# A change to a kernel

A Trainium2 kernel in Tile. Each change is traced through the code before it is run; then its result is given, and at the end why.

## The inputs

From the reference program:

~~~python
D_MODEL = 1024
BATCH = 1
SEQ = 256
DEPTH = 2
HEAD_DIM = 64
N_ATTN_HEADS = 8
N_KV_GROUPS = 2
GQA_RATIO = N_ATTN_HEADS // N_KV_GROUPS
ATTN_WIDTH = N_ATTN_HEADS * HEAD_DIM
N_MLP_GROUPS = 8
MLP_WIDTH = N_MLP_GROUPS * HEAD_DIM
MIX_WIDTH = ATTN_WIDTH + MLP_WIDTH
KV_WIDTH = N_KV_GROUPS * HEAD_DIM
N_BRANCH = 3
GATE_WIDTH = N_ATTN_HEADS * N_BRANCH
IN_SIZES = [ATTN_WIDTH] + [KV_WIDTH] * 6 + [GATE_WIDTH, MLP_WIDTH, MLP_WIDTH]
IN_WIDTH = ATTN_WIDTH + 6 * KV_WIDTH + GATE_WIDTH + 2 * MLP_WIDTH
ROT_DIM = HEAD_DIM // 4
ROPE_THETA = 500000.0
CMP_LEN = 32
CMP_STRIDE = 16
CMP_HIDDEN = 256
SEL_LEN = 64
N_SELECT = 16
WINDOW = 512
Q_BLOCK = 128
CHUNK = 128
D_FF = 2816
CONV_WIDTH = 3
PLE_DIM = 256
NORM_EPS = 1e-6
NEG = -1e30
FORCED = 1e9
kernel_name = "hybrid_nsa_gmlp_convffn_trunk"
_drawn_inputs = setup_inputs
def setup_inputs(seed: int = 0) -> dict:
    key = jax.random.key(seed)
    ks = jax.random.split(key, 32)
    L = DEPTH
    def nrm(k, shape, scale):
        return jax.random.normal(k, shape, dtype=jnp.float32) * scale
    def gain(k, shape):
        return 1.0 + nrm(k, shape, 0.05)
    return {
        "x": nrm(ks[0], (BATCH, SEQ, D_MODEL), 1.0),
        "p": nrm(ks[1], (DEPTH, BATCH, SEQ, PLE_DIM), 1.0),
        "pre_mix_g": gain(ks[2], (L, D_MODEL)),
        "w_in": nrm(ks[3], (L, D_MODEL, IN_WIDTH), D_MODEL ** -0.5),
        "cmp_pe": nrm(ks[4], (L, 2, CMP_LEN, HEAD_DIM), 0.1),
        "cmp_w1": nrm(ks[5], (L, 2, CMP_LEN * HEAD_DIM, CMP_HIDDEN), (CMP_LEN * HEAD_DIM) ** -0.5),
        "cmp_b1": nrm(ks[6], (L, 2, CMP_HIDDEN), 0.02),
        "cmp_w2": nrm(ks[7], (L, 2, CMP_HIDDEN, HEAD_DIM), CMP_HIDDEN ** -0.5),
        "cmp_b2": nrm(ks[8], (L, 2, HEAD_DIM), 0.02),
        "gmlp_ln_g": gain(ks[9], (L, MLP_WIDTH)),
        "gmlp_ln_b": nrm(ks[10], (L, MLP_WIDTH), 0.02),
        "gmlp_ws": nrm(ks[11], (L, N_MLP_GROUPS, CHUNK, CHUNK), 0.5 * CHUNK ** -0.5),
        "gmlp_bs": 1.0 + nrm(ks[12], (L, N_MLP_GROUPS, CHUNK), 0.1),
        "attn_out_g": gain(ks[13], (L, ATTN_WIDTH)),
        "mlp_out_g": gain(ks[14], (L, MLP_WIDTH)),
        "w_o": nrm(ks[15], (L, MIX_WIDTH, D_MODEL), MIX_WIDTH ** -0.5),
        "post_mix_g": gain(ks[16], (L, D_MODEL)),
        "pre_ffn_g": gain(ks[17], (L, D_MODEL)),
        "w_up": nrm(ks[18], (L, D_MODEL, 2 * D_FF), D_MODEL ** -0.5),
        "conv_w": nrm(ks[19], (L, CONV_WIDTH, 2 * D_FF), CONV_WIDTH ** -0.5),
        "conv_b": nrm(ks[20], (L, 2 * D_FF), 0.02),
        "w_down": nrm(ks[21], (L, D_FF, D_MODEL), D_FF ** -0.5),
        "post_ffn_g": gain(ks[22], (L, D_MODEL)),
        "ple_norm_g": gain(ks[23], (L, D_MODEL)),
        "w_ple_gate": nrm(ks[24], (L, D_MODEL, D_MODEL), D_MODEL ** -0.5),
        "w_ple_proj": nrm(ks[25], (L, PLE_DIM, D_MODEL), PLE_DIM ** -0.5),
    }
def setup_inputs(seed=0):
    import zlib
    import numpy as np
    out = dict(_drawn_inputs(seed))
    spreads = {}
    factors = {'cmp_b1': 3.416, 'gmlp_ln_g': 5.071, 'gmlp_ln_b': 23.874, 'ple_norm_g': 7.337}
    for name, (base, spread) in spreads.items():
        noise = np.random.default_rng([zlib.crc32(name.encode()), seed]).standard_normal(out[name].shape)
        drawn = base * np.exp(spread * noise) if base else spread * noise
        out[name] = __import__('jax').numpy.asarray(drawn.astype(out[name].dtype))
    for name, factor in factors.items():
        out[name] = (out[name] * factor).astype(out[name].dtype)
    return out
~~~

## The kernel

This version passes the check below.

~~~python
from contextlib import ExitStack
import numpy as np
import concourse.bass as bass
import concourse.tile as tile
from concourse import mybir
from concourse._compat import with_exitstack
F32 = mybir.dt.float32
F32R = mybir.dt.float32r
BF = mybir.dt.bfloat16
AF = mybir.ActivationFunctionType
ALU = mybir.AluOpType
P = 128
L = 2
S = 256
D = 1024
NF = 22
EPS = 1e-6
NEG = -1e30
QCOLS = [h * 64 + d for j in range(4) for h in (j, j + 4) for d in range(64)]
HEADS = [h for j in range(4) for h in (j, j + 4)]
GCOLS = [h * 3 + b for b in range(3) for h in HEADS]
C_KV = list(range(512, 768)) + list(range(768, 896)) + list(range(1024, 1152))
C_Q = QCOLS
C_V = list(range(896, 1024)) + list(range(1152, 1280)) + [1280 + c for c in GCOLS]
C_U = list(range(1304, 1816))
C_G = list(range(1816, 2328))
PAR = {}
_o = 0
for _n, _w in (("bs", 8), ("pe", 32), ("b1", 4), ("conv_w", 132), ("conv_b", 44), ("w2", 256), ("b2", 128)):
    PAR[_n] = (_o, _w)
    _o += _w
NPAR = _o
ROW = {}
_o = 0
for _n, _w in (("pre_mix", 1024), ("ln_g", 512), ("ln_b", 512), ("mlp_out", 512), ("attn_out", 512),
               ("post_mix", 1024), ("pre_ffn", 1024), ("post_ffn", 1024), ("ple", 1024)):
    ROW[_n] = (_o, _w)
    _o += _w
NROW = _o
CST = {}
_o = 0
for _n, _w in (("cos", 32), ("sin", 32), ("ccos", 16), ("csin", 16), ("mask", 256), ("cmask", 32),
               ("cones", 32), ("blk", 8), ("fold", 128), ("ident", 128)):
    CST[_n] = (_o, _w)
    _o += _w
NCST = _o
CHUNKS = []
CHUNKS += [(k, 2048) for k in (("KV", 0), ("KV", 1), ("Q", 0), ("Q", 1), ("G", 0), ("G", 1), ("w1", 0, 0), ("w1", 0, 1),
                               ("U", 0), ("U", 1), ("w1", 1, 0), ("w1", 1, 1))]
CHUNKS += [(("V", 0), 1120), (("V", 1), 1120)]
CHUNKS += [(("wo", i), 2048) for i in (2, 3, 0, 1)]
CHUNKS += [(("proj",), 2048)]
LAG = 7
TAIL = 3
FFN = []
_d = 0
for _f in range(NF):
    FFN.append(("up", _f))
    if _f >= LAG and (_f - LAG) % 2 == 1 and _d < 11 - TAIL:
        FFN.append(("down", _d))
        _d += 1
FFN += [("down", i) for i in range(_d, 11)]
CHUNKS += [(k, 2048) for k in FFN]
CHUNKS += [(("gate", n, i), 2048) for n in range(2) for i in range(2)]
NCH = len(CHUNKS)
CIDX = {c[0]: i for i, c in enumerate(CHUNKS)}
COFF = []
_o = 0
for _l in range(L):
    for _k, _w in CHUNKS:
        COFF.append(_o)
        _o += P * _w
WTOT = _o
HL_BUFS = 5
RAW_BUFS = 3
M_BUFS = 16
G_BUFS = 6
QX = (7, 7)
NUP = 0
XA = 3
TK = (0, 0, 0)
FINE = False
AX = (5, 1)
EL, TL, VL = 1, 2, 3
EV = 4
FL = [1.0] * 20
@with_exitstack
def tile_trunk(ctx: ExitStack, tc: tile.TileContext, x, pT, wst, par, rows, wsT, cst, out):
    nc = tc.nc
    E = ctx.enter_context
    keep = E(tc.tile_pool(name="keep", bufs=1))
    rawp = E(tc.tile_pool(name="rawp", bufs=RAW_BUFS))
    hlp = E(tc.tile_pool(name="hlp", bufs=HL_BUFS))
    parp = E(tc.tile_pool(name="parp", bufs=2))
    mp = E(tc.tile_pool(name="mp", bufs=M_BUFS))
    gp = E(tc.tile_pool(name="gp", bufs=G_BUFS))
    x0p = E(tc.tile_pool(name="x0p", bufs=1))
    kp = E(tc.tile_pool(name="kp", bufs=1))
    x1p = E(tc.tile_pool(name="x1p", bufs=1))
    sm = E(tc.tile_pool(name="sm", bufs=16))
    psp = E(tc.tile_pool(name="psp", bufs=8, space=bass.MemoryType.PSUM))
    E(tc.manual_schedule())
    cnt = [0]
    def nm(s):
        cnt[0] += 1
        return f"{s}_{cnt[0]}"
    def m(cols=512, dt=F32):
        return mp.tile([P, cols], dt, tag="m", name=nm("m"))
    def grow():
        return gp.tile([P, 512], F32, tag="g", name=nm("g"))
    def ps():
        return psp.tile([P, 512], F32, tag="ps", name=nm("ps"))
    def small(c=1):
        return sm.tile([P, c], F32, tag=f"s{c}", name=nm("s"), bufs={1: 16, 2: 16, 6: 2, 8: 6}.get(c, 4 if c < 48 else 2))
    raws, hls = {}, {}
    st = {"dma": 0, "split": 0, "col": 0, "fine": False, "old": 0, "tick": 0}
    finished = set()
    pend = []
    NT = L * NCH
    def emit_dma(parts=1):
        i = st["dma"]
        if i >= NT:
            return
        w = CHUNKS[i % NCH][1]
        r = rawp.tile([P, 2048], F32, tag="raw", name=nm("raw"))
        src = wst[COFF[i]:COFF[i] + P * w].rearrange("(p c) -> p c", p=P)
        for j in range(parts):
            a, b = j * w // parts, (j + 1) * w // parts
            nc.sync.dma_start(r[:, a:b], src[:, a:b])
        raws[i] = r
        st["dma"] += 1
    def split_high():
        i = st["split"]
        w = CHUNKS[i % NCH][1]
        a = st["col"]
        if a == 0:
            hls[i] = hlp.tile([P, 2, 2048], F32R, tag="hl", name=nm("hl"))
        b = a + (512 if st["fine"] else 1024)
        if b + 256 > w:
            b = w
        nc.scalar.activation(hls[i][:, 0, a:b], raws[i][:, a:b], AF.Copy)
        pend.append((i, a, b, b == w))
        st["col"] = b
        if b == w:
            st["col"] = 0
            st["split"] += 1
    def split_low():
        i, a, b, last = pend.pop(0)
        r, t = raws[i], hls[i]
        nc.vector.tensor_tensor(t[:, 1, a:b], r[:, a:b], t[:, 0, a:b].bitcast(F32), op=ALU.subtract)
        if last:
            raws.pop(i)
            emit_dma()
    def can_split():
        return st["split"] < NT and st["split"] - st["old"] < HL_BUFS
    def tick():
        st["tick"] += 1
        if st["fine"] or st["tick"] % 2 == 0:
            if pend:
                split_low()
            if can_split():
                split_high()
    def wget(l, key):
        i = l * NCH + CIDX[key]
        while st["split"] <= i:
            assert can_split(), (key, st)
            split_high()
        while pend and pend[0][0] <= i:
            split_low()
        return hls[i]
    def wdone(l, *keys):
        for key in keys:
            finished.add(l * NCH + CIDX[key])
        while st["old"] in finished:
            hls.pop(st["old"])
            st["old"] += 1
    h = keep.tile([P, 2, D], F32, name="h")
    cs = keep.tile([P, NCST], F32, name="cs")
    nc.sync.dma_start(h[:, 0], x[0:P, :])
    nc.sync.dma_start(cs, cst)
    def load_par(l):
        pt = parp.tile([P, NPAR], F32, tag="par", name=nm("par"))
        nc.sync.dma_start(pt, par[l])
        return pt
    def load_row(l, name):
        o, w = ROW[name]
        g = [grow() for _ in range(w // 512)]
        for i, v in enumerate(g):
            nc.sync.dma_start(v, rows[l, o + i * 512:o + (i + 1) * 512].partition_broadcast(P))
        return g
    g_in = load_row(0, "pre_mix")
    emit_dma(4)
    nc.sync.dma_start(h[:, 1], x[P:2 * P, :])
    for _ in range(RAW_BUFS - 1):
        emit_dma()
    pt = load_par(0)
    def C(n):
        o, w = CST[n]
        return cs[:, o:o + w]
    ident = C("ident")
    nhalf = keep.tile([P, 1], F32, name="nhalf")
    nc.vector.memset(nhalf, -0.5)
    junk = keep.tile([P, 512], BF, name="junk")
    sc = keep.tile([P, 2, 128], F32, name="sc")
    def new_x0():
        return x0p.tile([P, 2, 8, S], F32R, tag="x0", name=nm("X0"))
    X0 = new_x0()
    def load_ws(l):
        ws = [grow(), grow()]
        for i in range(2):
            nc.sync.dma_start(ws[i], wsT[l, :, i * 512:(i + 1) * 512])
            v = ws[i].rearrange("p (g t) -> p g t", g=4)
            nc.gpsimd.affine_select(v, v, pattern=[[0, 4], [1, P]], compare_op=ALU.is_ge, fill=0.0,
                                    base=0, channel_multiplier=-1)
        return ws
    def square_mean(src, acc):
        nc.scalar.activation(junk, src, AF.Square, scale=1.0 / 32, accum_out=acc)
    def rstd_of(ss, n):
        v = small()
        if n == 2:
            nc.vector.tensor_scalar(v, ss[:, 0:1], ss[:, 1:2], EPS, op0=ALU.add, op1=ALU.add)
        else:
            nc.vector.tensor_scalar(v, ss[:, 0:1], 2.0, EPS, op0=ALU.mult, op1=ALU.add)
        r = small()
        nc.gpsimd.tensor_tensor(r, v, nhalf, op=ALU.pow)
        return r
    def xpose(src, X, k0, t):
        b = ps()
        for c in range(4):
            nc.tensor.transpose(b[:, c * P:(c + 1) * P], src[:, c * P:(c + 1) * P], ident)
        bv = b.rearrange("p (k t) -> p k t", k=4)
        hi = X[:, 0, k0:k0 + 4, t * P:(t + 1) * P]
        nc.scalar.activation(hi, bv, AF.Copy)
        nc.vector.tensor_tensor(X[:, 1, k0:k0 + 4, t * P:(t + 1) * P], bv, hi.bitcast(F32), op=ALU.subtract)
    def mm3(o, X, k, t, w, start, stop):
        xh = X[:, 0, k, t * P:(t + 1) * P]
        xl = X[:, 1, k, t * P:(t + 1) * P]
        nc.tensor.matmul(o, xh, w[0], start=start, stop=False)
        nc.tensor.matmul(o, xh, w[1], start=False, stop=False)
        nc.tensor.matmul(o, xl, w[0], start=False, stop=stop)
    def norm_stat(t):
        ss = small(2)
        for n in range(2):
            square_mean(h[:, t, n * 512:(n + 1) * 512], ss[:, n:n + 1])
        return rstd_of(ss, 2)
    def gained(t, g):
        y = [m(), m()]
        for n in range(2):
            nc.vector.tensor_tensor(y[n], h[:, t, n * 512:(n + 1) * 512], g[n], op=ALU.mult)
        return y
    def xpose2(y, X, t):
        for n in range(2):
            xpose(y[n], X, 4 * n, t)
    def post_update(t, banks, gb):
        ss = small(2)
        tmp = [m(), m()]
        for n in range(2):
            square_mean(banks[n], ss[:, n:n + 1])
            nc.vector.tensor_tensor(tmp[n], banks[n], gb[n], op=ALU.mult)
        r = rstd_of(ss, 2)
        for n in range(2):
            hv = h[:, t, n * 512:(n + 1) * 512]
            nc.vector.scalar_tensor_tensor(hv, tmp[n], r, hv, op0=ALU.mult, op1=ALU.add)
    def rope(v, n, cos, sin, p=P):
        ab = m()[:p, :n * 32].rearrange("p (s n d) -> p s n d", s=2, n=n)
        a, b = ab[:, 0], ab[:, 1]
        nc.vector.tensor_tensor(a, v[:, :, 0:16], cos.unsqueeze(1).to_broadcast([p, n, 16]), op=ALU.mult)
        nc.vector.tensor_tensor(b[:, :, 0:8], v[:, :, 8:16], sin[:, 0:8].unsqueeze(1).to_broadcast([p, n, 8]),
                                op=ALU.mult)
        nc.vector.tensor_tensor(b[:, :, 8:16], v[:, :, 0:8], sin[:, 8:16].unsqueeze(1).to_broadcast([p, n, 8]),
                                op=ALU.mult)
        nc.vector.tensor_tensor(v[:, :, 0:16], a, b, op=ALU.add)
    def trans(o, ap):
        k = ap.shape[0]
        nc.tensor.transpose(o, ap, ident[:k, :k])
    def G(n):
        o, w = PAR[n]
        return pt[:, o:o + w]
    xpose2(gained(0, g_in), X0, 0)
    rs = [norm_stat(0), None]
    y_in = gained(1, g_in)
    rs[1] = norm_stat(1)
    for l in range(L):
        early = x1p.tile([P, 4, 1024], F32, tag="x1", name=nm("early"))
        kT = kp.tile([P, 2, 2, 528], F32R, tag="kt", name=nm("kT"))
        F = early[:, 0].rearrange("p (c t) -> p c t", c=4)
        def win(key, t, done, w=512, hooks={}):
            box = []
            def unit(k):
                if k == 0:
                    box.append(ps())
                W = wget(l, (key, k // 4))
                c0 = (k % 4) * w
                mm3(box[0][:, :w], X0, k, t, (W[:, 0, c0:c0 + w], W[:, 1, c0:c0 + w]), k == 0, k == 7)
                if k % 4 == 3 and t == 1:
                    wdone(l, (key, k // 4))
                if k == 7:
                    done(box.pop())
                if k in hooks:
                    hooks[k]()
            return [(w / 800.0, lambda k=k: unit(k)) for k in range(8)]
        todo = []
        due = [0.0, 0.0]
        def run(units, ticks=True):
            for c, u in units:
                u()
                due[1] += c if ticks else 0.0
                while due[1] >= 0.64:
                    due[1] -= 0.64
                    tick()
        def fill(c):
            due[0] += c
            while todo and due[0] > 0:
                due[0] -= todo[0][0]
                run([todo.pop(0)])
            due[0] = min(due[0], 0.0)
        def drain():
            fill(1e6)
            due[0] = 0.0
        def d4(z):
            return z.rearrange("p (n s d) -> p n s d", n=8, s=2)
        def heads_evac(z, t, o, n0):
            v = d4(z)
            nc.scalar.activation(v[:, :, 0, :], o.rearrange("p (n d) -> p n d", n=8), AF.Copy, scale=rs[t])
            rope(v[:, n0:, 0, :], 8 - n0, C("cos")[:, t * 16:(t + 1) * 16], C("sin")[:, t * 16:(t + 1) * 16])
            nc.vector.tensor_copy(v[:, :, 1, :], v[:, :, 0, :])
        def k_trans(t, z):
            b = ps()
            for c in range(4):
                trans(b[:, c * P:(c + 1) * P], z[:, c * P:(c + 1) * P])
            b2 = ps()
            for gi in range(2):
                for i, br in enumerate((0, 1) if t == 0 else (1, 0)):
                    c = 4 + br * 2 + gi
                    trans(b2[:, (gi * 2 + i) * P:(gi * 2 + i + 1) * P], z[:, c * P:(c + 1) * P])
            bv = b.rearrange("p (c t) -> p c t", c=4)
            nc.scalar.activation(F[0:64, :, t * P:(t + 1) * P], bv[0:64], AF.Copy)
            if t == 0:
                nc.scalar.activation(F[64:128, :, 0:127], bv[64:128, :, 1:128], AF.Copy)
            else:
                nc.scalar.activation(F[64:128, :, 127:255], bv[64:128], AF.Copy)
            o0 = 256 if t == 0 else 0
            b2v = b2.rearrange("p (g c) -> p g c", g=2)
            hi = kT[:, 0, :, o0:o0 + 256]
            nc.scalar.activation(hi, b2v, AF.Copy)
            nc.vector.tensor_tensor(kT[:, 1, :, o0:o0 + 256], b2v, hi.bitcast(F32), op=ALU.subtract)
        q2 = [None, None]
        def q_trans(t, z):
            q2[t] = [m(512, F32R), m(512, F32R)]
            bs = [ps(), ps()]
            for i in range(8):
                trans(bs[i // 4][:, (i % 4) * P:(i % 4 + 1) * P], z[:, i * P:(i + 1) * P])
            for half in range(2):
                qv = q2[t][half]
                nc.scalar.activation(qv, bs[half], AF.Copy)
                nc.vector.tensor_tensor(qv[64:128], bs[half][64:128], qv[64:128].bitcast(F32), op=ALU.subtract)
        zkv = [early[:, 1], early[:, 2]]
        zq = early[:, 3]
        run(win("KV", 0, lambda o: heads_evac(zkv[0], 0, o, 4), hooks={QX[l]: lambda: xpose2(y_in, X0, 1)}))
        ln = load_row(l, "ln_g") + load_row(l, "ln_b")
        ws = load_ws(l)
        run(win("KV", 1, lambda o: heads_evac(zkv[1], 1, o, 4), hooks={5: lambda: k_trans(0, zkv[0])}))
        run(win("Q", 0, lambda o: heads_evac(zq, 0, o, 0), hooks={5: lambda: k_trans(1, zkv[1])}))
        vn = [m(), m()]
        ug = [None, None]
        def gmlp_v(t, o):
            v = m()
            nc.scalar.activation(v, o, AF.Gelu_apprx_tanh, scale=rs[t])
            return v
        def gmlp_ln(t, v):
            bst = small(6)
            nc.vector.bn_stats(bst, v)
            mv = small(2)
            nc.vector.bn_aggr(mv, bst)
            ve = small()
            nc.vector.tensor_scalar(ve, mv[:, 1:2], EPS, None, op0=ALU.add)
            r = small()
            nc.gpsimd.tensor_tensor(r, ve, nhalf, op=ALU.pow)
            nc.vector.tensor_scalar(v, v, mv[:, 0:1], r, op0=ALU.subtract, op1=ALU.mult)
            nc.vector.tensor_tensor(v, v, ln[0], op=ALU.mult)
            for i in range(2):
                nc.vector.tensor_tensor(
                    vn[i].rearrange("p (g c d) -> p g c d", g=4, c=2)[:, :, t, :],
                    v[:, i * 256:(i + 1) * 256].rearrange("p (g d) -> p g d", g=4),
                    ln[1][:, i * 256:(i + 1) * 256].rearrange("p (g d) -> p g d", g=4), op=ALU.add)
        def gmlp_u(t, o):
            ug[t] = m()
            nc.scalar.activation(ug[t], o, AF.Gelu_apprx_tanh, scale=rs[t])
        Xc = [None, None]
        def cmp_x(kv):
            xf = m()
            pe = G("pe")[:, kv * 16:(kv + 1) * 16]
            Xc[kv] = [m(512, F32R), m(512, F32R)]
            xv = xf.rearrange("p (e g n) -> p e g n", e=16, g=2)
            nc.gpsimd.memset(xv[:, :, :, 15:16], 0.0)
            for half in range(2):
                src = F[:, 2 * kv:2 * kv + 2, 16 * half:16 * half + 240].rearrange(
                    "p g (n e two) -> p e g n two", e=8, two=2)[:, :, :, :, 0]
                pv = pe[:, half * 8:(half + 1) * 8].unsqueeze(2).unsqueeze(3).to_broadcast([P, 8, 2, 15])
                nc.vector.tensor_tensor(xv[:, half * 8:(half + 1) * 8, :, 0:15], src, pv, op=ALU.add)
            for half in range(2):
                v = Xc[kv][half].rearrange("p (e s c) -> p e s c", e=8, s=2)
                sv = xf[:, half * 256:(half + 1) * 256].rearrange("p (e c) -> p e c", e=8)
                nc.scalar.activation(v[:, :, 0, :], sv, AF.Copy)
                nc.vector.tensor_tensor(v[:, :, 1, :], sv, v[:, :, 0, :].bitcast(F32), op=ALU.subtract)
        yc = [None, None]
        def cmp_w1(kv):
            box = []
            def unit(j):
                if j == 0:
                    box.append(ps())
                o = box[0]
                for i in range(4 * j, 4 * j + 4):
                    W = wget(l, ("w1", kv, i // 8))
                    xs = Xc[kv][i // 8][:, (i % 8) * 64:(i % 8) * 64 + 64]
                    for s in range(2):
                        nc.tensor.matmul(o[0:64, 0:256], xs, W[:, s, (i % 8) * 256:(i % 8) * 256 + 256],
                                         start=(i == 0 and s == 0), stop=(i == 15 and s == 1))
                if j % 2 == 1:
                    wdone(l, ("w1", kv, j // 2))
                if j == 3:
                    yc[kv] = m()
                    nc.scalar.activation(yc[kv][0:64, 0:256], o[0:64, 0:256], AF.Copy)
                    box.pop()
            return [(0.86, lambda j=j: unit(j)) for j in range(4)]
        def cmp_hid(kv, y):
            o = ps()
            n = 32 if kv == 0 else 128
            hh = m()
            for c in range(2):
                nc.tensor.matmul(o[:, c * P:c * P + n], y[0:64, c * P:(c + 1) * P], C("fold")[0:64, 0:n],
                                 start=True, stop=True)
            for c in range(2):
                nc.scalar.activation(hh[:, c * P:c * P + n], o[:, c * P:c * P + n], AF.Gelu_apprx_tanh,
                                     bias=G("b1")[:, kv * 2 + c:kv * 2 + c + 1])
            return hh
        zv = [None, None]
        gates = small(48)
        def gate_of(t):
            return gates[:, t * 24:(t + 1) * 24]
        def v_evac(t, o):
            zv[t] = m()
            nc.scalar.activation(zv[t][:, 0:280], o[:, 0:280], AF.Copy, scale=rs[t])
            nc.scalar.activation(gate_of(t), zv[t][:, 256:280], AF.Tanh, scale=0.5)
            nc.gpsimd.tensor_scalar(gate_of(t), gate_of(t), 0.5, 0.5, op0=ALU.mult, op1=ALU.add)
        def half_stat(src, g):
            ss = small(2)
            square_mean(src, ss[:, 0:1])
            r = rstd_of(ss, 1)
            nc.vector.scalar_tensor_tensor(src, src, r, g, op0=ALU.mult, op1=ALU.mult)
        scr = [None]
        A = [dict(sums=small(16)) for _ in range(2)]
        def att_S(t, hp):
            gi = hp % 2
            at = A[t]
            qq = q2[t][hp // 4][:, (hp % 4) * P:(hp % 4 + 1) * P]
            b = ps()
            if t == 0:
                sp = m()
                sx, p = sp[:, 0:256], sp[:, 256:512]
            else:
                if hp == 0:
                    scr[0] = x0p.tile([P, 8, 512], F32, tag="x0", name=nm("scr"))
                sx, p = scr[0][:, hp % 2], scr[0][:, 2 + hp % 2]
            mn = small(2)
            c0 = 256 if t == 0 else 0
            for i in range(2):
                nc.tensor.matmul(b[:, c0:512], qq, kT[:, i, gi, c0:512], start=(i == 0), stop=(i == 1))
            if t == 0:
                srcs = [b[:, 256:384], b[:, 384:512]]
                dst = [sx[:, 0:128], sx[:, 128:256]]
                msk = C("mask")[:, 0:128]
            else:
                win1 = b[:, 0:128]
                srcs = [b[:, 128:384].rearrange("p (b c) -> p b c", b=2),
                        bass.AP(tensor=win1.tensor, offset=win1.offset,
                                ap=[list(win1.ap[0]), [384, 2], [1, 128]])]
                dst = [sx[:, i * 256:(i + 1) * 256].rearrange("p (b c) -> p b c", b=2) for i in range(2)]
                msk = C("mask").rearrange("p (b c) -> p b c", b=2)
            for i in range(2):
                nc.vector.tensor_tensor_reduce(dst[i], srcs[i], msk, -0.125, 3e38, ALU.add, ALU.min,
                                               mn[:, i:i + 1])
            at["s", hp] = sx, mn, p
        def att_E(t, hp):
            at = A[t]
            sx, mn, p = at.pop(("s", hp))
            n = 128 if t == 0 else 256
            for i in range(2):
                nc.scalar.activation(p[:, i * n:(i + 1) * n], sx[:, i * n:(i + 1) * n], AF.Exp, scale=-1.0,
                                     bias=mn[:, i:i + 1], accum_out=at["sums"][:, i * 8 + hp:i * 8 + hp + 1])
            at["p", hp] = p
        def att_T(t, hp):
            at = A[t]
            p = at.pop(("p", hp))
            nb = 2 if t == 0 else 4
            b = ps()
            for i in range(nb):
                nc.tensor.transpose(b[:, i * P:(i + 1) * P], p[:, i * P:(i + 1) * P], ident)
            pT_ = m() if t == 0 else scr[0][:, 4 + hp % 3]
            if t == 0 or hp % 4 < EV:
                nc.scalar.activation(pT_[:, 0:nb * P], b[:, 0:nb * P], AF.Copy)
            else:
                nc.vector.tensor_copy(pT_[:, 0:nb * P], b[:, 0:nb * P])
            at["pt", hp] = pT_
        def att_V(t, hp):
            at = A[t]
            gi = hp % 2
            if hp % 4 == 0:
                at["ob"] = ps()
            ob = at["ob"]
            pT_ = at.pop(("pt", hp))
            for br in range(2):
                o = ob[:, br * 256 + (hp % 4) * 64:br * 256 + (hp % 4) * 64 + 64]
                c0 = br * 128 + gi * 64
                if t == 0:
                    nc.tensor.matmul(o, pT_[:, br * P:(br + 1) * P], zv[0][:, c0:c0 + 64], start=True, stop=True)
                else:
                    for i, kt in enumerate((1, 0)):
                        nc.tensor.matmul(o, pT_[:, (br * 2 + i) * P:(br * 2 + i + 1) * P], zv[kt][:, c0:c0 + 64],
                                         start=(i == 0), stop=(i == 1))
        def att_O(t, q0):
            at = A[t]
            ob = at["ob"]
            if q0 == 0:
                at["ao"] = m()
            cf = small(8)
            cv = cf.rearrange("p (b n) -> p b n", b=2)
            sums = at["sums"].rearrange("p (b n) -> p b n", b=2)[:, :, q0:q0 + 4]
            nc.vector.reciprocal(cv, sums)
            gt = gate_of(t).rearrange("p (b n) -> p b n", b=3)[:, 1:3, q0:q0 + 4]
            nc.vector.tensor_tensor(cv, cv, gt, op=ALU.mult)
            tmp = m() if t == 0 else scr[0][:, 7]
            nc.vector.tensor_tensor(tmp.rearrange("p (n d) -> p n d", n=8), ob.rearrange("p (n d) -> p n d", n=8),
                                    cf.unsqueeze(2).to_broadcast([P, 8, 64]), op=ALU.mult)
            nc.vector.tensor_tensor(at["ao"][:, q0 * 64:q0 * 64 + 256], tmp[:, 0:256], tmp[:, 256:512], op=ALU.add)
        def att_C(t):
            at = A[t]
            b = ps()
            for hp in range(8):
                qq = q2[t][hp // 4][:, (hp % 4) * P:(hp % 4 + 1) * P]
                nc.tensor.matmul(b[:, hp * 32:(hp + 1) * 32].rearrange("p (i n) -> p i n", i=2), qq,
                                 kT[:, :, hp % 2, 512:528], start=True, stop=True)
            sv = sc[:, t].rearrange("p (h n) -> p h n", h=8)
            bv = b[:, 0:256].rearrange("p (h i n) -> p h i n", h=8, i=2)
            nc.vector.tensor_tensor(sv, bv[:, :, 0], C("cmask")[:, t * 16:(t + 1) * 16].unsqueeze(1).to_broadcast(
                [P, 8, 16]), op=ALU.add)
            nc.vector.tensor_tensor(sv, sv, bv[:, :, 1], op=ALU.add)
        def att_cmp(t):
            at = A[t]
            s3 = sc[:, t].rearrange("p (h n) -> p h n", h=8)
            mx = small(8)
            nc.vector.tensor_reduce(mx, s3, axis=mybir.AxisListType.X, op=ALU.max)
            nc.vector.tensor_tensor(s3, s3, mx.unsqueeze(2).to_broadcast([P, 8, 16]), op=ALU.subtract)
            nc.scalar.activation(sc[:, t], sc[:, t], AF.Exp, scale=0.125)
            on = C("cones")[:, t * 16:(t + 1) * 16].unsqueeze(1).to_broadcast([P, 8, 16])
            nc.vector.tensor_tensor(s3, s3, on, op=ALU.mult)
            s8 = small(8)
            nc.vector.tensor_reduce(s8, s3, axis=mybir.AxisListType.X, op=ALU.add)
            nc.vector.tensor_scalar(s8, s8, 1e-30, None, op0=ALU.max)
            c8 = small(8)
            nc.vector.reciprocal(c8, s8)
            nc.vector.tensor_tensor(c8, c8, gate_of(t)[:, 0:8], op=ALU.mult)
            nc.vector.tensor_tensor(s3, s3, c8.unsqueeze(2).to_broadcast([P, 8, 16]), op=ALU.mult)
        def att_cmpT(t):
            at = A[t]
            b = ps()
            nc.tensor.transpose(b[:, 0:P], sc[:, t], ident)
            at["pc"] = m()
            nc.vector.tensor_copy(at["pc"][:, 0:P], b[:, 0:P])
        def att_cmpV(t):
            at = A[t]
            at["oc"] = ps()
            nc.tensor.matmul(at["oc"], at["pc"][:, 0:P], vbd[0], start=True, stop=True)
        def att_end(t):
            at = A[t]
            nc.vector.tensor_tensor(at["ao"], at["ao"], at["oc"], op=ALU.add)
            half_stat(at["ao"], g_attn[0])
        def att_x(t):
            xpose(A[t].pop("ao"), X1, 0, t)
            A[t].clear()
        mixo = {}
        def wo_unit(t, k, n):
            if t not in mixo:
                mixo[t] = [ps(), ps()]
            W = wget(l, ("wo", k // 2))
            c0 = (k % 2) * 1024 + n * 512
            mm3(mixo[t][n], X1, k, t, (W[:, 0, c0:c0 + 512], W[:, 1, c0:c0 + 512]), k == 4, k == 3)
        def steps(hooks, early_s):
            seq = [(t, hp) for t in range(2) for hp in range(8)]
            for i in range(16 + VL):
                if early_s <= i < 16:
                    att_S(*seq[i])
                if 0 <= i - EL < 16:
                    att_E(*seq[i - EL])
                if 0 <= i - TL < 16:
                    att_T(*seq[i - TL])
                if i in hooks:
                    hooks[i]()
                fill(FL[i])
                if 0 <= i - VL < 16:
                    t, hp = seq[i - VL]
                    att_V(t, hp)
                    if hp % 4 == 3:
                        att_O(t, hp - 3)
        kc = [None]
        def cmp_k(hid):
            kc[0] = m()
            v = kc[0]
            oc = ps()
            for c in range(2):
                nc.tensor.matmul(oc[0:32, 0:64], hid[:, c * P:c * P + 32], G("w2")[:, c * 64:(c + 1) * 64],
                                 start=(c == 0), stop=(c == 1))
            nc.vector.tensor_tensor(v[0:32, 0:64], oc[0:32, 0:64], G("b2")[0:32, 0:64], op=ALU.add)
            rope(v[0:32, 0:64].rearrange("p (n d) -> p n d", n=1), 1, C("ccos")[0:32], C("csin")[0:32], p=32)
            nc.vector.tensor_copy(v[0:32, 64:128], v[0:32, 0:64])
        def cmp_kT():
            oc = ps()
            trans(oc[:, 0:32], kc[0][0:32, 0:128])
            ocv = oc[:, 0:32].rearrange("p (g n) -> p g n", g=2)
            nc.scalar.activation(kT[:, 0, :, 512:528], ocv, AF.Copy)
            nc.vector.tensor_tensor(kT[:, 1, :, 512:528], ocv, kT[:, 0, :, 512:528].bitcast(F32), op=ALU.subtract)
        vbd = [None]
        def cmp_v(hid):
            oc = ps()
            for c in range(2):
                nc.tensor.matmul(oc[:, 0:64], hid[:, c * P:(c + 1) * P], G("w2")[:, 128 + c * 64:128 + (c + 1) * 64],
                                 start=(c == 0), stop=(c == 1))
            vc = m()
            nc.vector.tensor_tensor(vc[:, 0:64], oc[:, 0:64], G("b2")[:, 64:128], op=ALU.add)
            vbd[0] = m()
            nc.vector.tensor_tensor(vbd[0].rearrange("p (b d) -> p b d", b=8),
                                    vc[:, 0:64].unsqueeze(1).to_broadcast([P, 8, 64]),
                                    C("blk").unsqueeze(2).to_broadcast([P, 8, 64]), op=ALU.mult)
        gv = [None, None]
        hid = [None, None]
        def put(d, i, v):
            d[i] = v
        st["fine"] = FINE
        run(win("Q", 1, lambda o: heads_evac(zq, 1, o, 0), hooks={3: lambda: q_trans(0, zq)}))
        run(win("G", 0, lambda o: put(gv, 0, gmlp_v(0, o)), hooks={3: lambda: q_trans(1, zq)}))
        run(win("G", 1, lambda o: put(gv, 1, gmlp_v(1, o)), hooks={1: lambda: cmp_x(0)}))
        run(cmp_w1(0))
        run(win("U", 0, lambda o: gmlp_u(0, o),
                hooks={0: lambda: cmp_x(1), 1: lambda: put(hid, 0, cmp_hid(0, yc[0])), 3: lambda: gmlp_ln(0, gv[0]),
                       5: lambda: cmp_k(hid[0]), 6: lambda: gmlp_ln(1, gv[1])}))
        run(cmp_w1(1))
        run(win("U", 1, lambda o: gmlp_u(1, o),
                hooks={0: lambda: cmp_kT(), 1: lambda: put(hid, 1, cmp_hid(1, yc[1])), 3: lambda: att_C(0),
                       4: lambda: cmp_v(hid[1]), 5: lambda: (att_C(1), att_S(0, 0)), 6: lambda: att_S(0, 1)}))
        g_mlp = load_row(l, "mlp_out")
        g_attn = load_row(l, "attn_out")
        mixb = [None, None]
        def mixing():
            for i in range(2):
                mixb[i] = ps()
                for gg in range(4):
                    nc.tensor.matmul(mixb[i][:, gg * P:(gg + 1) * P], ws[i][:, gg * P:(gg + 1) * P],
                                     vn[i][:, gg * P:(gg + 1) * P], start=True, stop=True)
        def mixed(t):
            for i in range(2):
                ov = mixb[i].rearrange("p (g c d) -> p g c d", g=4, c=2)
                bs = G("bs")[:, i * 4:(i + 1) * 4].unsqueeze(2).to_broadcast([P, 4, 64])
                dst = mlp[t][:, i * 256:(i + 1) * 256].rearrange("p (g d) -> p g d", g=4)
                mx = m()[:, 0:256].rearrange("p (g d) -> p g d", g=4)
                nc.vector.tensor_tensor(mx, ov[:, :, t, :], bs, op=ALU.add)
                nc.vector.tensor_tensor(dst, mx, dst, op=ALU.mult)
            half_stat(mlp[t], g_mlp[0])
        pp = {}
        ppt = []
        pf = grow()
        nc.sync.dma_start(pf, pT[l])
        ph, pl = m(512, F32R), m(512, F32R)
        def p_split():
            nc.scalar.activation(ph, pf, AF.Copy)
            nc.vector.tensor_tensor(pl, pf, ph.bitcast(F32), op=ALU.subtract)
        def proj(t, n):
            W = wget(l, ("proj",))
            o = ps()
            for k in range(2):
                xh = ph[:, k * 256 + t * P:k * 256 + (t + 1) * P]
                xl = pl[:, k * 256 + t * P:k * 256 + (t + 1) * P]
                c0 = k * 1024 + n * 512
                hi, lo = W[:, 0, c0:c0 + 512], W[:, 1, c0:c0 + 512]
                nc.tensor.matmul(o, xh, hi, start=(k == 0), stop=False)
                nc.tensor.matmul(o, xh, lo, start=False, stop=False)
                nc.tensor.matmul(o, xl, hi, start=False, stop=(k == 1))
            if not ppt:
                ppt.append(kp.tile([P, 4, 512], F32, tag="kt", name=nm("pp")))
            pp[t, n] = ppt[0][:, t * 2 + n]
            nc.scalar.activation(pp[t, n], o, AF.Copy, scale=0.5)
            if (t, n) == (1, 1):
                wdone(l, ("proj",))
        mlp = ug
        X1 = x1p.tile([P, 2, 8, S], F32R, tag="x1", name=nm("X1"))
        todo += win("V", 0, lambda o: v_evac(0, o), 280)
        todo += win("V", 1, lambda o: v_evac(1, o), 280)
        def w_o(t, k0, outer=False, hooks={}):
            def unit(k, n):
                wo_unit(t, k, n)
                if t == 1 and k % 2 == 1 and n == 1:
                    wdone(l, ("wo", k // 2))
                if (k, n) in hooks:
                    hooks[k, n]()
            kn = [(k, n) for k in range(k0, k0 + 4) for n in range(2)]
            if outer:
                kn.sort(key=lambda v: v[1])
            return [(0.64, lambda k=k, n=n: unit(k, n)) for k, n in kn]
        gpost, gffn = [], []
        def mlp_x(t):
            if t == 1:
                gpost.extend(load_row(l, "post_mix"))
                gffn.extend(load_row(l, "pre_ffn"))
            xpose(mlp[t], X1, 4, t)
            todo.extend(w_o(t, 4))
        def cmp_out(t):
            att_cmpV(t)
            att_end(t)
        steps({0: mixing, 2: lambda: mixed(0), 3: lambda: mixed(1), 4: lambda: mlp_x(0), 5: lambda: mlp_x(1),
               6: lambda: att_cmp(0), 8: lambda: att_cmpT(0), 9: lambda: att_cmp(1), 11: lambda: att_cmpT(1),
               12: lambda: cmp_out(0), 14: lambda: att_x(0), 17: lambda: att_cmpV(1)}, 2)
        p_split()
        att_end(1)
        drain()
        def mix_update(t):
            post_update(t, mixo[t], gpost)
            r = norm_stat(t)
            y = [m(), m()]
            for n in range(2):
                nc.vector.scalar_tensor_tensor(y[n], h[:, t, n * 512:(n + 1) * 512], r, gffn[n],
                                               op0=ALU.mult, op1=ALU.mult)
            return y
        run(w_o(0, 0, hooks={(3, 0): lambda: att_x(1)}), TK[0])
        ya = mix_update(0)
        X0 = new_x0()
        run(w_o(1, 0, True, hooks={(XA, 1): lambda: xpose2(ya, X0, 0)}), TK[1])
        yb = mix_update(1)
        for t in range(2):
            for n in range(2):
                proj(t, n)
                if TK[2]:
                    tick()
                    tick()
        st["fine"] = False
        gT = {}
        cw = G("conv_w")
        cb = G("conv_b")
        def up_mm(f, o, t0, t1):
            W = wget(l, ("up", f))
            for s in range(2):
                ov = o[:, s * 256 + t0 * P:s * 256 + t1 * P]
                for k in range(8):
                    c0 = k * 256 + s * 128
                    hi, lo = W[:, 0, c0:c0 + 128], W[:, 1, c0:c0 + 128]
                    xh, xl = X0[:, 0, k, t0 * P:t1 * P], X0[:, 1, k, t0 * P:t1 * P]
                    nc.tensor.matmul(ov, hi, xh, start=(k == 0), stop=False)
                    nc.tensor.matmul(ov, hi, xl, start=False, stop=False)
                    nc.tensor.matmul(ov, lo, xh, start=False, stop=(k == 7))
                    if k % 2 == 1 and (t1 - t0 == 2 or k % 4 == 3):
                        tick()
            if t1 == 2:
                wdone(l, ("up", f))
        def up(f, o=None):
            if o is None:
                o = ps()
                up_mm(f, o, 0, 2)
            c = m()
            for s in range(2):
                ci = s * NF + f
                nc.scalar.activation(c[:, s * 256:(s + 1) * 256], o[:, s * 256:(s + 1) * 256], AF.Identity,
                                     bias=cb[:, ci:ci + 1], scale=cw[:, 88 + ci:88 + ci + 1])
            for s in range(2):
                ci = s * NF + f
                cv = c[:, s * 256:(s + 1) * 256]
                ov = o[:, s * 256:(s + 1) * 256]
                nc.vector.scalar_tensor_tensor(cv[:, 1:256], ov[:, 0:255], cw[:, 44 + ci:45 + ci], cv[:, 1:256],
                                               op0=ALU.mult, op1=ALU.add)
                nc.vector.scalar_tensor_tensor(cv[:, 2:256], ov[:, 0:254], cw[:, ci:ci + 1], cv[:, 2:256],
                                               op0=ALU.mult, op1=ALU.add)
                if s == 0:
                    sl = m()
                    nc.scalar.activation(sl[:, 0:256], cv, AF.Silu)
            nc.vector.tensor_tensor(c[:, 256:512], c[:, 256:512], sl[:, 0:256], op=ALU.mult)
            gt = m(512, F32R)
            nc.scalar.activation(gt[:, 0:256], c[:, 256:512], AF.Copy)
            nc.vector.tensor_tensor(gt[:, 256:512], c[:, 256:512], gt[:, 0:256].bitcast(F32), op=ALU.subtract)
            gT[f] = gt
        fo = [[ps(), ps()] for _ in range(2)]
        def down_unit(f, t, n):
            W = wget(l, ("down", f // 2))
            xh = gT[f][:, t * P:(t + 1) * P]
            xl = gT[f][:, 256 + t * P:256 + (t + 1) * P]
            c0 = (f % 2) * 1024 + n * 512
            hi, lo = W[:, 0, c0:c0 + 512], W[:, 1, c0:c0 + 512]
            nc.tensor.matmul(fo[t][n], xh, hi, start=(f == 0), stop=False)
            nc.tensor.matmul(fo[t][n], xh, lo, start=False, stop=False)
            nc.tensor.matmul(fo[t][n], xl, hi, start=False, stop=(f == NF - 1))
        T0 = 11 - TAIL
        uo = [ps() for _ in range(NUP)]
        for f in range(NUP):
            up_mm(f, uo[f], 0, 1)
        xpose2(yb, X0, 1)
        for f in range(NUP):
            up_mm(f, uo[f], 1, 2)
            up(f, uo[f])
        for kind, i in FFN:
            if kind == "up":
                if i >= NUP:
                    up(i)
                if i == NF - 6:
                    gpost = load_row(l, "post_ffn")
                    gple = load_row(l, "ple")
            elif i < T0:
                for t in range(2):
                    for f in (2 * i, 2 * i + 1):
                        for n in range(2):
                            down_unit(f, t, n)
                            tick()
                wdone(l, ("down", i))
        npt = load_par(l + 1) if l + 1 < L else None
        yp = None
        for t in range(2):
            for n in range(2):
                for f in range(2 * T0, NF):
                    down_unit(f, t, n)
                    if t == 1 and n == 1 and f % 2 == 1:
                        wdone(l, ("down", f // 2))
                    tick()
                    if t == 1 and n == 1 and f == 2 * T0 + 3:
                        xpose2(yp, X1, 0)
            post_update(t, fo[t], gpost)
            yp = gained(t, gple)
            if t == 0:
                rg = [norm_stat(0), None]
        hr = [small(), small()]
        nc.vector.tensor_scalar(hr[0], rg[0], 0.5, None, op0=ALU.mult)
        rg[1] = norm_stat(1)
        nc.vector.tensor_scalar(hr[1], rg[1], 0.5, None, op0=ALU.mult)
        def gate(t, n, hooks={}):
            o = ps()
            for c in range(2):
                W = wget(l, ("gate", n, c))
                for kk in range(4):
                    k = c * 4 + kk
                    mm3(o, X1, k, t, (W[:, 0, kk * 512:(kk + 1) * 512], W[:, 1, kk * 512:(kk + 1) * 512]),
                        k == 0, k == 7)
                    if t == 1 and kk == 3:
                        wdone(l, ("gate", n, c))
                    tick()
                    if k in hooks:
                        hooks[k]()
            th = m()
            nc.scalar.activation(th, o, AF.Tanh, scale=hr[t])
            nc.vector.scalar_tensor_tensor(th, th, 1.0, pp[t, n], op0=ALU.add, op1=ALU.mult)
            hv = h[:, t, n * 512:(n + 1) * 512]
            nc.vector.tensor_tensor(hv, hv, th, op=ALU.add)
            if l + 1 == L:
                nc.sync.dma_start(out[t * P:(t + 1) * P, n * 512:(n + 1) * 512], hv)
        gate(0, 0)
        if l + 1 < L:
            g_in = load_row(l + 1, "pre_mix")
        gate(0, 1, hooks={3: lambda: xpose2(yp, X1, 1)})
        if l + 1 < L:
            y0 = gained(0, g_in)
            rs = [norm_stat(0), None]
        gate(1, 0)
        gate(1, 1, hooks={1: lambda: xpose2(y0, X0, 0)} if l + 1 < L else {})
        if l + 1 < L:
            y_in = gained(1, g_in)
            rs[1] = norm_stat(1)
            pt = npt
def _rope_tables(pos):
    inv = (np.float32(500000.0) ** (-np.arange(8, dtype=np.float32) / np.float32(8))).astype(np.float32)
    ang = pos.astype(np.float32)[:, None] * inv[None, :]
    c, s = np.cos(ang).astype(np.float32), np.sin(ang).astype(np.float32)
    return np.concatenate([c, c], 1), np.concatenate([-s, s], 1)
def _constants():
    c = np.zeros((P, NCST), np.float32)
    def put(n, a):
        o, w = CST[n]
        c[:a.shape[0], o:o + w] = a
    cos, sin = _rope_tables(np.arange(S))
    put("cos", np.concatenate([cos[:P], cos[P:]], 1))
    put("sin", np.concatenate([sin[:P], sin[P:]], 1))
    n = np.arange(P) % 16
    ccos, csin = _rope_tables(n * 16 + 31)
    put("ccos", ccos)
    put("csin", csin)
    q = np.arange(P)
    mask = np.zeros((P, 256), np.float32)
    mask[:, :P] = np.where(q[None, :] <= q[:, None], 0.0, NEG)
    put("mask", mask)
    ok = [(np.arange(16)[None, :] * 16 + 31) <= (t * P + q)[:, None] for t in range(2)]
    ok = np.concatenate(ok, 1)
    put("cmask", np.where(ok, 0.0, NEG).astype(np.float32))
    put("cones", ok.astype(np.float32))
    put("blk", (q[:, None] // 16 == np.arange(8)[None, :]).astype(np.float32))
    put("fold", (np.arange(64)[:, None] % 32 == q[None, :] % 32).astype(np.float32))
    put("ident", np.eye(P, dtype=np.float32))
    return c
def _chunk(a, key, l):
    n = key[0]
    if n in ("G", "U", "KV", "Q", "V"):
        cols = {"G": C_G, "U": C_U, "KV": C_KV, "Q": C_Q, "V": C_V}[n]
        w = a["w_in"][l][key[1] * 512:(key[1] + 1) * 512][:, cols]
        return w.reshape(4, P, len(cols)).transpose(1, 0, 2).reshape(P, -1)
    if n == "w1":
        w = a["cmp_w1"][l, key[1]].reshape(16, P, 256)[key[2] * 8:(key[2] + 1) * 8]
        return w.transpose(1, 0, 2).reshape(P, -1)
    if n == "wo":
        w = a["w_o"][l]
        rows = QCOLS + list(range(512, 1024))
        w = w[rows][key[1] * 256:(key[1] + 1) * 256]
        return w.reshape(2, P, 1024).transpose(1, 0, 2).reshape(P, -1)
    if n == "proj":
        return a["w_ple_proj"][l].reshape(2, P, 1024).transpose(1, 0, 2).reshape(P, -1)
    if n == "up":
        f = key[1]
        w = a["w_up"][l].reshape(8, P, 2, NF, P)[:, :, :, f]
        return w.transpose(1, 0, 2, 3).reshape(P, -1)
    if n == "down":
        w = a["w_down"][l][key[1] * 256:(key[1] + 1) * 256]
        return w.reshape(2, P, 1024).transpose(1, 0, 2).reshape(P, -1)
    w = a["w_ple_gate"][l][key[2] * 512:(key[2] + 1) * 512, key[1] * 512:(key[1] + 1) * 512]
    return w.reshape(4, P, 512).transpose(1, 0, 2).reshape(P, -1)
def _layout(inputs):
    a = {k: np.asarray(v) for k, v in inputs.items()}
    wst = np.empty((WTOT,), np.float32)
    for l in range(L):
        for i, (key, w) in enumerate(CHUNKS):
            o = COFF[l * NCH + i]
            wst[o:o + P * w] = _chunk(a, key, l).reshape(-1)
    par = np.zeros((L, P, NPAR), np.float32)
    def put(l, n, v):
        o, w = PAR[n]
        par[l, :, o:o + w] = v
    for l in range(L):
        put(l, "bs", a["gmlp_bs"][l].T)
        put(l, "pe", a["cmp_pe"][l].reshape(2, 16, P).transpose(2, 0, 1).reshape(P, 32))
        put(l, "b1", a["cmp_b1"][l].reshape(4, P).T)
        put(l, "conv_w", a["conv_w"][l].reshape(132, P).T)
        put(l, "conv_b", a["conv_b"][l].reshape(44, P).T)
        put(l, "w2", a["cmp_w2"][l].reshape(4, P, 64).transpose(1, 0, 2).reshape(P, 256))
        put(l, "b2", np.broadcast_to(a["cmp_b2"][l].reshape(1, 128), (P, 128)))
    rows = np.concatenate([a["pre_mix_g"], a["gmlp_ln_g"], a["gmlp_ln_b"], a["mlp_out_g"],
                           a["attn_out_g"][:, QCOLS], a["post_mix_g"], a["pre_ffn_g"], a["post_ffn_g"],
                           a["ple_norm_g"]], 1)
    wsT = a["gmlp_ws"].transpose(0, 3, 1, 2).reshape(L, P, 1024)
    pT = a["p"][:, 0].transpose(0, 2, 1).reshape(L, 2, P, S).transpose(0, 2, 1, 3).reshape(L, P, 512)
    arrs = dict(x=a["x"][0], pT=pT, wst=wst, par=par, rows=rows, wsT=wsT, cst=_constants())
    return {k: np.ascontiguousarray(v) for k, v in arrs.items()}
def kernel(**inputs):
    import concourse.bacc as _bacc
    from concourse.bass_utils import run_bass_kernel_spmd as _run
    nc = _bacc.Bacc("TRN2", target_bir_lowering=False, num_devices=1)
    arrays, args = {}, []
    for name, a in _layout(inputs).items():
        arrays[f"in_{name}_dram"] = a
        args.append(nc.dram_tensor(f"in_{name}_dram", a.shape, mybir.dt.from_np(a.dtype), kind="ExternalInput").ap())
    args.append(nc.dram_tensor("out_0_dram", (S, D), F32, kind="ExternalOutput").ap())
    with tile.TileContext(nc) as tc:
        tile_trunk(tc, *args)
    r = _run(nc, [arrays], core_ids=[0])
    return r.results[0]["out_0_dram"].reshape(1, S, D)
~~~

## The check

Each version is built for the chip and then run in the instruction-level simulator with its race detector on. The run must end, and the outputs must be finite and agree with the reference within bounds. A version can fail by a data race, a semaphore race, a deadlock, NaN or inf, wrong values, a read of memory that it has not written, or a refusal by the build. The simulator fills memory that was never written with NaN and refuses most reads of bytes that still belong to an earlier tile. Tile gives a tile its slot at its first write; tiles of one tag take their slots in the order in which the code first writes them, while other ready work may be reordered; a deadlock over slots is found when the kernel is built.

## Change 1, to the kernel above

~~~diff
--- before.py
+++ after.py
@@ -77,10 +77,12 @@
 G_BUFS = 6
 QX = (7, 7)
 NUP = 0
-XA = 3
+XA = (3, 0)
+NPJ = 0
+HK = (0, 1, 3, 5, 6, 8, 7, 11, 9, 13, 10, 12, 16)
 TK = (0, 0, 0)
 FINE = False
-AX = (5, 1)
+AX = (7, 0)
 EL, TL, VL = 1, 2, 3
 EV = 4
 FL = [1.0] * 20
@@ -461,7 +463,7 @@
             else:
                 if hp == 0:
                     scr[0] = x0p.tile([P, 8, 512], F32, tag="x0", name=nm("scr"))
-                sx, p = scr[0][:, hp % 2], scr[0][:, 2 + hp % 2]
+                sx, p = scr[0][:, hp % 2], scr[0][:, 2 + hp % 3]
             mn = small(2)
             c0 = 256 if t == 0 else 0
             for i in range(2):
@@ -496,7 +498,7 @@
             b = ps()
             for i in range(nb):
                 nc.tensor.transpose(b[:, i * P:(i + 1) * P], p[:, i * P:(i + 1) * P], ident)
-            pT_ = m() if t == 0 else scr[0][:, 4 + hp % 3]
+            pT_ = m() if t == 0 else scr[0][:, 5 + hp % 2]
             if t == 0 or hp % 4 < EV:
                 nc.scalar.activation(pT_[:, 0:nb * P], b[:, 0:nb * P], AF.Copy)
             else:
@@ -707,18 +709,24 @@
             return [(0.64, lambda k=k, n=n: unit(k, n)) for k, n in kn]
         gpost, gffn = [], []
         def mlp_x(t):
-            if t == 1:
+            xpose(mlp[t], X1, 4, t)
+            if t == 0:
+                todo.extend(w_o(0, 4))
+                todo.extend(pj[:NPJ])
+            else:
                 gpost.extend(load_row(l, "post_mix"))
                 gffn.extend(load_row(l, "pre_ffn"))
-            xpose(mlp[t], X1, 4, t)
-            todo.extend(w_o(t, 4))
+        def att_x0():
+            att_x(0)
+            todo.extend(w_o(0, 0))
         def cmp_out(t):
             att_cmpV(t)
             att_end(t)
-        steps({0: mixing, 2: lambda: mixed(0), 3: lambda: mixed(1), 4: lambda: mlp_x(0), 5: lambda: mlp_x(1),
-               6: lambda: att_cmp(0), 8: lambda: att_cmpT(0), 9: lambda: att_cmp(1), 11: lambda: att_cmpT(1),
-               12: lambda: cmp_out(0), 14: lambda: att_x(0), 17: lambda: att_cmpV(1)}, 2)
-        p_split()
+        pj = [(1.28, lambda t=t, n=n: proj(t, n)) for t in range(2) for n in range(2)]
+        steps({HK[0]: mixing, HK[1]: lambda: mixed(0), HK[2]: lambda: mlp_x(0), HK[3]: p_split,
+               HK[4]: lambda: att_cmp(0), HK[5]: lambda: att_cmpT(0), HK[6]: lambda: mixed(1), HK[7]: lambda: cmp_out(0),
+               HK[8]: lambda: mlp_x(1), HK[9]: att_x0, HK[10]: lambda: att_cmp(1),
+               HK[11]: lambda: att_cmpT(1), HK[12]: lambda: att_cmpV(1)}, 2)
         att_end(1)
         drain()
         def mix_update(t):
@@ -729,17 +737,12 @@
                 nc.vector.scalar_tensor_tensor(y[n], h[:, t, n * 512:(n + 1) * 512], r, gffn[n],
                                                op0=ALU.mult, op1=ALU.mult)
             return y
-        run(w_o(0, 0, hooks={(3, 0): lambda: att_x(1)}), TK[0])
         ya = mix_update(0)
+        run(w_o(1, 4, hooks={AX: lambda: att_x(1)}), TK[0])
         X0 = new_x0()
-        run(w_o(1, 0, True, hooks={(XA, 1): lambda: xpose2(ya, X0, 0)}), TK[1])
+        run(w_o(1, 0, True, hooks={XA: lambda: xpose2(ya, X0, 0)}), TK[1])
         yb = mix_update(1)
-        for t in range(2):
-            for n in range(2):
-                proj(t, n)
-                if TK[2]:
-                    tick()
-                    tick()
+        run(pj[NPJ:], TK[2])
         st["fine"] = False
         gT = {}
         cw = G("conv_w")
~~~

### Trace

1. Hunks in order.
 - Constants: `XA` becomes a tuple, `NPJ = 0`, `HK` is new, and `AX = (7, 0)`.
 - `att_S`: `p` for t=1 moves to `scr[0][:, 2 + hp % 3]`.
 - `att_T`: `pT_` for t=1 moves to `scr[0][:, 5 + hp % 2]`.
 - `mlp_x`: xpose comes first, only t=0 queues `w_o(0, 4)`, and t=1 only loads rows (tag "g").
 - `att_x0` is new and queues `w_o(0, 0)`. The hook table is re-timed through `HK`, with `p_split` inside the steps (tag "m").
 - After `drain()`: `mix_update(0)`, `w_o(1, 4)` with `att_x(1)` hooked, new X0, `w_o(1, 0, True)`, `mix_update(1)`, then `pj`.

2. Do the `scr` planes collide? sx uses planes 0-1, p uses 2-4, pT_ uses 5-6, and `tmp` uses 7, so they are disjoint.
 - p: E(hp) writes at step hp+1 (counted in t=1 indices) and T(hp) reads at hp+2. E(hp+1) precedes T(hp) in that step but writes the next plane mod 3. E(hp+3) is at hp+4.
 - pT_: T(hp) is at hp+2 and V(hp) at hp+3. T(hp+1) at hp+3 takes the other parity, and T(hp+2) at hp+4 follows V(hp).
 - Every value is therefore read before its plane is rewritten in program order, and Tile adds the waits.

3. Hook times: mixing 0, mixed(0) 1, mlp_x(0) 3, p_split 5, att_cmp(0) 6, mixed(1) 7, att_cmpT(0) 8, mlp_x(1) 9, att_cmp(1) 10, cmp_out(0) 11, att_cmpT(1) 12, att_x0 13, att_cmpV(1) 16. All thirteen are distinct, so no dict key is lost, and the loop reaches 18.

4. Are producers ahead of hooks?
 - V units cost 0.35 and `FL` gives 1.0 per step, so three units run in each of steps 0, 1 and 2. That makes nine units, and zv[0] and gate 0 exist at step 2. att_V(0,0) is at step 3.
 - Three units at step 3 and three at step 4 give fifteen. The sixteenth runs at step 5, so zv[1] and gate 1 exist well before att_cmp(1) at 10 and att_V(1,0) at 11.
 - att_O(0,4) is at step 10, and cmp_out(0) at 11 needs that `ao` and the `pc` of step 8. att_x0 at 13 pops `ao` and clears A[0] after the last t=0 use.
 - att_end(1) follows the loop, and so follows att_O(1,4) at 18 and `oc` at 16. The order holds.

5. Accumulation flags in `wo_unit`: start at k==4, stop at k==3.
 - For t=0, todo order gives k=4..7 and then, after att_x0, k=0..3. `drain()` finishes them before `mix_update(0)` reads mixo[0].
 - For t=1, `w_o(1, 4)` runs k=4..7, then `w_o(1, 0, True)` runs k=0..3 for n=0 and then for n=1. The two n are separate banks, so one group's start does not clear the other's bits; the Trainium skill's PSUM page makes the clear whole-bank.
 - The hook key (7, 0) lies in k=4..7, so att_x(1) writes X1[:, :, 0:4, 128:256] before `w_o(1, 0)` reads it. Key (3, 0) is in range too, and `X0 = new_x0()` precedes it.

6. Can the weight ring overflow? `wdone` for a wo chunk fires only at t==1, so wo2, wo3, wo0 and wo1 all stay live through the steps.
 - V0 and V1 finish at step 5. Then old = index of wo2, and the split may go to old+5: wo2, wo3, wo0, wo1, proj.
 - `w_o(0, 0)` needs old+3, so `assert can_split()` holds. At the end of `w_o(1, 4)`, wo2 and wo3 retire; (1,1) and (3,1) retire wo0 and wo1. proj is wanted after that.
 - No t=0 reader remains when a chunk is popped, because of `drain()`. The ring fits exactly, with five slots.

7. Tag "m", 16 slots: does early `p_split` overfill it? ph and pl take slots at first write, step 5.
 - q2[0][0] dies after att_S(0,3), and vn dies after mixing.
 - Step 5: q2 3, ug[1] 1, vbd 1, zv 2, sp 2, pT_ 2, ph/pl 2 give 13.
 - Step 7 at T(0,5): q2 3 (q2[0][1] dying), ug[1], vbd, zv 2, ph/pl 2, ao 1, sp 3, pT_ 2 give 15. sp5 then dies, and `mx` in mixed(1) brings it back to at most 15.
 - Step 8: q2[1] 2, ug[1], vbd, zv 2, ph/pl 2, ao, sp 2, pT_ 2, pc give 14.
 - Later t=1 `sx`, `p`, `pT_` and `tmp` live in scr. After the loop, ya, tmp, yb, ph/pl and ao stay below this.
 - No allocation waits on a later release.

8. Tag "g", 6 slots. In order: g_mlp, g_attn, pf, post ×2, ffn ×2. At mlp_x(1), step 9, ln and ws have been read (mixing at 0), pf was read at step 5, and g_mlp was last read in mixed(1) at 7. Live afterwards: g_attn plus four, which is five. Both lists are filled before `mix_update(0)` indexes them.

9. PSUM, 8 banks: mixb is now held from 0 to 7.
 - At step 5: mixb 2, V box 1 until it closes, mixo[0] 2, ob 1 make six at most, and att_S, att_T and xpose banks are emptied in place.
 - At 11: mixo[0] 2, oc 1, ob 1. At 16-18: mixo[0] 2, ob 1, oc 1.
 - mixo[1] opens only after mix_update(0) has emitted the last reads of mixo[0]. Two open banks plus transients is no strain.

10. Shared single slots.
 - "x0": old X0's last reader is V1 at step 5, scr first writes at step 8, scr's last use is att_O(1,4), and new X0 writes at the (3,0) hook.
 - "x1": early's last readers, q_trans and cmp_x, end by U 0, and X1 first writes at step 3.
 - "kt": with `NPJ = 0`, `pj[:0]` is empty, so pp's first write comes in `run(pj[NPJ:], TK[2])`, after the last kT read in att_S(1,7). A nonzero NPJ would matter here; zero settles it.

11. proj operands: ph and pl are written at step 5 from pf, whose DMA is issued before the steps. `run` with TK[2]=0 adds nothing to due[1], calls four units in (t, n) order, and (1,1) retires proj as before. Each `lambda t=t, n=n` binds its own values. No operand changes engine or dtype.

12. Weighing: no ordering, slot or flag fault was found. The riskiest new access is `w_o(0, 0)` holding four wo chunks while proj needs the fifth slot. It closes on `st["split"] - st["old"] < HL_BUFS` with HL_BUFS = 5. The next tightest is tag "m" at 15 of 16. The forecast is a pass, with the residual risk in a miscounted slot leading to deadlock.

Verdict before the run: it passes the check (chance of passing: 88 in 100).

### Result

The version passed the check.

## Why change 1 passed

A near version read memory that it had not written, or went out of bounds:

~~~text
RuntimeError: Attempt to read data for sbuf tensor m_182_982 (id: 143) accessed memory that's potentially conflicting with
  - m_9_116 (line 110, id: 19)
~~~

From that version to this one:

~~~diff
--- before.py
+++ after.py
@@ -80,5 +80,5 @@
 XA = (3, 0)
 NPJ = 0
-HK = (0, 1, 3, 5, 6, 8, 7, 9, 10, 11, 12, 14, 16)
+HK = (0, 1, 3, 5, 6, 8, 7, 11, 9, 13, 10, 12, 16)
 TK = (0, 0, 0)
 FINE = False
~~~

The easiest place to break is `ao`. `att_O(t, q0)` fills it in halves: `at["ao"][:, q0 * 64:q0 * 64 + 256]`. The second half comes from `att_O(0, 4)`, called when `hp % 4 == 3` for hp 7; with `VL` = 3 that is i = 7 + 3 = 10, and in `steps` the `att_V`/`att_O` calls come after `hooks[i]()`. `att_end(0)`, inside `cmp_out(0)`, adds `at["oc"]` to the whole 512-column `ao`, so its hook needs i of at least 11.

`HK[7]` is that hook. This version has 11. The near version had 9, when only `att_O(0, 0)`, at i = 6, had written columns 0:256; columns 256:512 were read with no write before them. They sit in a recycled "m" slot, and the message reports exactly that: tile `m_182` read over bytes conflicting with `m_9`. The message names no statement, but counting the `nm` calls in order, weight-chunk tiles included, gives the number 182 to the `ao` that `att_O(0, 0)` makes. No other moved hook in the near line comes ahead of its producer: `att_x0` at 11 still follows i = 10.

The deciding rule, that the hook which reads the whole `ao` must come after `att_O(0, 4)` at i = 10 has written its second half, is in the code; the refusal is the message's.

On a chip. No chip run of this version is shown, and a pass in the simulator leaves that open.

The trace in hindsight. Step 4 decided it: "att_O(0,4) is at step 10, and cmp_out(0) at 11 needs that `ao`", which recounts correctly. Step 12 nonetheless named the weight ring as riskiest, not this one-step margin.

Step 7 has one false count: "sp 2, pT_ 2, pc give 14" at step 8. `att_T(0, 6)` has read its `sp` before the hook writes `pc`, leaving one `sp`; the total is 13. The verdict is unaffected, since the 15 at step 7, which still counts the dying `q2[0][1]`, holds as an upper bound.

The ring of five, the g count of five and the V units (nine after step 2, the sixteenth in step 5) hold. The pass settles the doubt over slots: no deadlock was found. No step rested on left-out lines.

To carry over. When hook times in a software-pipelined schedule move, compute for each hook the step in which the last partial write of every tile it reads is issued, and check whether hooks run before or after that write within the step.
